# A change to a kernel

A Trainium2 kernel in raw Bass. Each change is traced through the code before it is run; then its result is given, and at the end why.

## The inputs

From the reference program:

~~~python
D_MODEL = 1024
BATCH = 1
SEQ = 256
DEPTH = 1
DEC_BATCH = 8
DEC_SEQ = 4
PAST_LEN = 2048
PAGE_SIZE = 128
D_MIX = D_MODEL
GLA_WIDTH = D_MIX // 2
GLA_HEADS = 4
GLA_DV = GLA_WIDTH // GLA_HEADS
GLA_KDIM = GLA_WIDTH // 2
GLA_DK = GLA_KDIM // GLA_HEADS
GLA_LOWRANK = 16
GLA_NORMALIZER = 16.0
HGRN_WIDTH = D_MIX - GLA_WIDTH
HGRN_EXPAND = 128
HGRN_HEADS = HGRN_WIDTH // HGRN_EXPAND
HGRN_DK = HGRN_EXPAND
HGRN_FDIM = HGRN_HEADS * HGRN_DK
HGRN_DV = HGRN_WIDTH // HGRN_HEADS
D_IN = 2 * GLA_KDIM + 2 * GLA_WIDTH + GLA_LOWRANK + 2 * HGRN_FDIM + 2 * HGRN_WIDTH
CHUNK = 64
N_EXPERTS = 32
TOP_K = 4
D_FF = D_MODEL
SWIGLU_LIMIT = 7.0
SWIGLU_ALPHA = 1.702
MOE_BLOCK = 128
PLE_DIM = 256
EPS = 1e-6
kernel_name = 'hymba_gla_hgrn2_moe_ple_step'
_drawn_inputs = setup_inputs
def setup_inputs(seed: int = 0) -> dict:
    key = jax.random.key(seed)
    ks = jax.random.split(key, 25)
    f32 = jnp.float32
    def nrm(k, shape, scale):
        return jax.random.normal(k, shape, f32) * scale
    return {
        'x_prompt': nrm(ks[0], (BATCH, SEQ, D_MODEL), 1.0),
        'x_sample': nrm(ks[1], (DEC_BATCH, DEC_SEQ, D_MODEL), 1.0),
        'p_prompt': nrm(ks[2], (DEPTH, BATCH, SEQ, PLE_DIM), 1.0),
        'p_sample': nrm(ks[3], (DEPTH, DEC_BATCH, DEC_SEQ, PLE_DIM), 1.0),
        'state_gla': nrm(ks[4], (DEPTH, DEC_BATCH, GLA_HEADS, GLA_DK, GLA_DV), 0.5),
        'state_hgrn': nrm(ks[5], (DEPTH, DEC_BATCH, HGRN_HEADS, HGRN_DK, HGRN_DV), 0.5),
        'g_mix': 1.0 + nrm(ks[6], (DEPTH, D_MODEL), 0.1),
        'w_in': nrm(ks[7], (DEPTH, D_MODEL, D_IN), D_MODEL ** -0.5),
        'w_gk2': nrm(ks[8], (DEPTH, GLA_LOWRANK, GLA_KDIM), GLA_LOWRANK ** -0.5),
        'b_gk2': nrm(ks[9], (DEPTH, GLA_KDIM), 0.1),
        'gn_gla': 1.0 + nrm(ks[10], (DEPTH, GLA_DV), 0.1),
        'lb_logits': nrm(ks[11], (DEPTH + 1, HGRN_FDIM), 0.1),
        'gn_hgrn': 1.0 + nrm(ks[12], (DEPTH, HGRN_DV), 0.1),
        'w_out': nrm(ks[13], (DEPTH, D_MIX, D_MODEL), D_MIX ** -0.5),
        'g_ffn': 1.0 + nrm(ks[14], (DEPTH, D_MODEL), 0.1),
        'w_router': nrm(ks[15], (DEPTH, D_MODEL, N_EXPERTS), D_MODEL ** -0.5),
        'b_router': nrm(ks[16], (DEPTH, N_EXPERTS), 0.01),
        'w_gu': nrm(ks[17], (DEPTH, N_EXPERTS, D_MODEL, 2 * D_FF), D_MODEL ** -0.5),
        'b_gu': nrm(ks[18], (DEPTH, N_EXPERTS, 2 * D_FF), 0.02),
        'w_dn': nrm(ks[19], (DEPTH, N_EXPERTS, D_FF, D_MODEL), D_FF ** -0.5),
        'b_dn': nrm(ks[20], (DEPTH, N_EXPERTS, D_MODEL), 0.02),
        'g_ple': 1.0 + nrm(ks[21], (DEPTH, D_MODEL), 0.1),
        'w_ple_gate': nrm(ks[22], (DEPTH, D_MODEL, D_MODEL), D_MODEL ** -0.5),
        'w_ple_proj': nrm(ks[23], (DEPTH, PLE_DIM, D_MODEL), PLE_DIM ** -0.5),
        'g_final': 1.0 + nrm(ks[24], (D_MODEL,), 0.1),
    }
def setup_inputs(seed=0):
    import zlib
    import numpy as np
    out = dict(_drawn_inputs(seed))
    spreads = {}
    factors = {'b_gu': 6.013, 'b_dn': 6.925, 'g_ple': 3.56}
    for name, (base, spread) in spreads.items():
        noise = np.random.default_rng([zlib.crc32(name.encode()), seed]).standard_normal(out[name].shape)
        drawn = base * np.exp(spread * noise) if base else spread * noise
        out[name] = __import__('jax').numpy.asarray(drawn.astype(out[name].dtype))
    for name, factor in factors.items():
        out[name] = (out[name] * factor).astype(out[name].dtype)
    return out
~~~

## The kernel

This version passes the check below. Parts that the changes do not touch are left out, as marked.

~~~python
from contextlib import ExitStack
import concourse.bass as bass
from concourse import mybir
F32 = mybir.dt.float32
I32 = mybir.dt.int32
U32 = mybir.dt.uint32
ALU = mybir.AluOpType
ACT = mybir.ActivationFunctionType
AX_X = mybir.AxisListType.X
P = 128
BANK = 512
EPS = 1e-6
SLOTS = 64
# ... lines 14 to 17 left out
class Links:
    def __init__(self, eng, sem, base=0):
        self.eng, self.sem, self.base, self.n = eng, sem, base, 0
    def add(self, ins):
        self.n += 1
        ins.then_inc(self.sem, 1)
    def wait(self):
        self.eng.wait_ge(self.sem, self.base + self.n)
def build(nc, io, out):
    D = io["x_prompt"].shape[2]
    L = io["x_prompt"].shape[1]
    SB, SL = io["x_sample"].shape[:2]
    S = SB * SL
    T = L + S
    E = io["w_router"].shape[2]
# ... lines 33 to 37 left out
    KD = D // P
    KF = FF // P
    TT = L // P
    NT = TT + 1
# ... lines 42 to 49 left out
    tiles = [(t * P, P) for t in range(TT)] + [(L, S)]
# ... lines 51 to 60 left out
    NG = len(group_cols)
    Z_Q1, Z_K1, Z_Q2, Z_F2, Z_V, Z_I2, Z_G1, Z_G2 = 0, 2, 4, 8, 12, 16, 20, 24
    NZ = NG * G
    WSLOTS = 4
    UNITS = KD + KF // 2
    UCOLS = 2 * FF
    assert 2 * FF == 2 * D
    with ExitStack() as ctx:
        def sb(name, shape, dt=F32):
            return ctx.enter_context(nc.sbuf_tensor(name, shape, dt))
        def sem(name):
            return ctx.enter_context(nc.semaphore(name))
        ring = sb("ring", [P, UNITS * UCOLS])
# ... lines 74 to 115 left out
        y2 = [blk[:, (4 + 2 * i) * bc:(6 + 2 * i) * bc] for i in range(2)]
        assert 8 * bc <= WSLOTS * KD * P and KF == KD and bc == BANK == D // 2 == FF // 2
        tok = sb("tok", [P, NT, D])
        hT = sb("hT", [P, KD, T])
        aT = sb("aT", [P, KD, T])
# ... lines 121 to 134 left out
        squares = tok[:].rearrange("p t d -> p (t d)")[:, 0:KD * T].rearrange("p (c t) -> p c t", t=T)
        pgt = blk[:, 0:2 * T].rearrange("p (i t) -> p i t", t=T)
        fin = blk[:, 2 * T:(2 + KD) * T].rearrange("p (c t) -> p c t", t=T)
# ... lines 138 to 141 left out
        rcol = sb("rcol", [P, NT])
        rinv = sb("rinv", [P, T])
        lnbuf = sb("lnbuf", [P, T])
        ident = sb("ident", [P, P])
        ones = sb("ones", [P, P])
# ... lines 147 to 154 left out
        eps = sb("eps", [P, 1])
# ... lines 156 to 189 left out
        ps = ctx.enter_context(nc.psum_tensor("ps", [P, 8, BANK], F32))
# ... lines 191 to 208 left out
        sq_ready = sem("sq_ready")
        ss_ready = sem("ss_ready")
        act_link = sem("act_link")
        rinv_ready = sem("rinv_ready")
# ... lines 213 to 218 left out
        w_loaded = [sem(f"w_loaded{i}") for i in range(WSLOTS)]
# ... lines 220 to 261 left out
        rc_done = sem("rc_done")
        rc_copied = sem("rc_copied")
# ... lines 264 to 266 left out
        xg_ready = sem("xg_ready")
        pg_scaled = sem("pg_scaled")
        h3_ready = sem("h3_ready")
        fin_ready = sem("fin_ready")
# ... lines 271 to 280 left out
        u_used = sem("u_used")
# ... lines 282 to 291 left out
        hid_ready = sem("hid_ready")
        hT_done = sem("hT_done")
        hT_copied = sem("hT_copied")
        yr_copied = sem("yr_copied")
        st_done = sem("st_done")
# ... lines 297 to 302 stand in the diff
        ov_xT_done = sem("ov_xT_done")
        ov_xT_copied = sem("ov_xT_copied")
        ov_gu_done = sem("ov_gu_done")
        ov_gate = sem("ov_gate")
        ov_chain = sem("ov_chain")
        ov_sig = sem("ov_sig")
        ov_hid = sem("ov_hid")
        ov_hT_done = sem("ov_hT_done")
        ov_hT_copied = sem("ov_hT_copied")
        ov_y_done = sem("ov_y_done")
        ov_y_copied = sem("ov_y_copied")
        ov_st_done = sem("ov_st_done")
# ... lines 315 to 321 stand in the diff
        out_stored = sem("out_stored")
        block = ctx.enter_context(nc.Block())
        LOOP_G = 5
# ... lines 325 to 331 stand in the diff
        PAIRS_E = E // 2
        CB_ALL = (PAIRS_E - 1) * (KD // 2)
        U_ALL = E * UNITS
        def unit_src(e, c):
# ... lines 336 to 339 left out
        def unit_dst(c):
            v = ring[:, c * UCOLS:(c + 1) * UCOLS]
# ... lines 342 to 345 left out
        def overflow_blocks(eng, most, body, after=None):
            n = eng.alloc_register(f"blocks_{eng.engine.name}")
            eng.reg_mov(n, 0)
            with eng.If(most > SLOTS):
# ... lines 350 to 358 left out
        def _(sp):
            cols = [(io["w_in"], c0 + j * P) for c0 in group_cols for j in range(G)]
            cols += [(io["w_out"], j * P) for j in range(KD)]
            def load_cols(i):
                w, c0 = cols[i]
                if i >= WSLOTS:
                    last = i - WSLOTS
                    if last < NZ:
                        sp.wait_ge(z_done, last + 1)
                    else:
                        sp.wait_ge(h_done, last - NZ + 1)
                sp.dma_start(wst[:, i % WSLOTS], w[0, :, c0:c0 + P].rearrange("(c p) n -> p c n", p=P)) \
                    .then_inc(w_loaded[i % WSLOTS], 16)
# ... lines 372 to 375 left out
            def load_state(u):
                sp.dma_start(states[u], state_dram(io["state_gla"], io["state_hgrn"], u)).then_inc(state_loaded[u], 16)
# ... lines 378 to 382 left out
            sp.wait_ge(att_done, HEADS)
# ... lines 384 to 387 left out
            sp.wait_ge(s_ready, 1)
            sp.dma_start(out[2][0, 0].rearrange("(u h) k v -> (h k) u v", h=2), s_hist[:, 0:PAIRS, NCH - 1, :]) \
                .then_inc(sp_stored, 16)
            sp.dma_start(out[3][0, 0].rearrange("h k v -> k h v"), s_hist[:, PAIRS:KU, NCH - 1, :]).then_inc(sp_stored, 16)
            for h in range(HEADS):
                if h in LATE_HEADS:
                    load_cols(NZ + LATE_HEADS.index(h))
                if h >= GH or h % 2 == 1:
                    u = h // 2 if h < GH else h - GH + PAIRS
                    sp.wait_ge(su_used, h + 1)
                    sp.dma_start(state_dram(out[4], out[5], u), states[u]).then_inc(s0_stored, 16)
            sp.wait_ge(su_done, HEADS)
            sp.dma_start(b_dn[0:E, :], io["b_dn"][0]).then_inc(bdn_loaded, 16)
            sp.wait_ge(o_ready, HEADS)
            sp.wait_ge(sp_stored, 16 * 2)
            sp.wait_ge(s0_stored, 16 * KU)
            for c in range(UNITS):
                if c < KD - WSLOTS:
                    load_cols(NZ + WSLOTS + c)
                sp.dma_start(unit_dst(c), unit_src(0, c)).then_inc(u_loaded[c], 16)
            for e in range(1, E):
                for c in range(UNITS):
                    sp.wait_ge(u_used, (e - 1) * UNITS + c + 1)
                    sp.dma_start(unit_dst(c), unit_src(e, c)).then_inc(u_loaded[c], 16)
            most = most_rows(sp)
            def load_block(n, e, j):
                sp.wait_ge(u_used, U_ALL)
                sp.wait_ge(ov_sel, n * 2 + 1)
                for c in range(UNITS):
                    sp.dma_start(unit_dst(c), unit_src(e, c)).then_inc(u_loaded[c], 16)
            def reload_last(n):
                sp.wait_ge(ov_added, n * KD)
                sp.dma_start(unit_dst(UNITS - 1), unit_src(E - 1, UNITS - 1)).then_inc(u_loaded[UNITS - 1], 16)
            overflow_blocks(sp, most, load_block, reload_last)
            for c in range(KD // 2):
# ... lines 423 to 435 stand in the diff
            lk.add(pool.memset(ident[:], 0.0))
            lk.add(pool.memset(ones[:], 1.0))
            lk.add(pool.memset(reset[:], 1.0))
            lk.add(pool.memset(maskf, 1.0))
            lk.add(pool.memset(seqmask[:], 1.0))
            lk.add(pool.memset(eps[:], EPS))
            lk.add(pool.memset(bgu[:], 0.0))
            lk.add(pool.iota(iota_i, pattern=[[1, BLOCKS * SLOTS]], base=1, channel_multiplier=0))
            lk.wait()
            pool.affine_select(out=ident[:], in_=ident[:], compare_op=ALU.not_equal, fill=1.0, base=0,
                               pattern=[[-1, P]], channel_multiplier=1).then_inc(consts_ready, 1)
            pool.dma_start(bgu[0:E, :], io["b_gu"][0]).then_inc(bgu_loaded, 16)
            pool.affine_select(out=upper[:], in_=ones[:], compare_op=ALU.is_gt, fill=0.0, base=0,
                               pattern=[[1, P]], channel_multiplier=-1).then_inc(consts_ready, 1)
            pool.memset(reset[:, 0:L].rearrange("p (n c) -> p n c", c=CHUNK)[:, :, 0:1], 0.0).then_inc(consts_ready, 1)
            pool.memset(reset[:, L:T].rearrange("p (n c) -> p n c", c=SL)[:, :, 0:1], 0.0).then_inc(consts_ready, 1)
            lk.add(pool.affine_select(out=maskf, in_=maskf, compare_op=ALU.is_ge, fill=0.0, base=0,
                                      pattern=[[1, P + 32]], channel_multiplier=-1))
            lk.wait()
# ... lines 455 to 457 left out
            lk.wait()
# ... lines 459 to 462 left out
            lk.wait()
# ... lines 464 to 466 left out
            for j in range(4):
                pool.dma_start(smask[j * S:(j + 1) * S, :], seqmask[:]).then_inc(smask_loaded, 16)
# ... lines 469 to 480 left out
            for h in range(HEADS):
# ... lines 482 to 485 left out
                pool.tensor_tensor(vmask[0:S, h % 2], tok[0:S, TT, h * P:(h + 1) * P].unsqueeze(1).to_broadcast([S, SB, P]),
                                   seqmask[0:S, :].unsqueeze(2).to_broadcast([S, SB, P]), ALU.mult).then_inc(vm_ready, 1)
            pool.wait_ge(ss_ready, 2)
            pool.memset(tok[32:64, TT, :], 0.0).then_inc(tok_zeroed, 1)
            pool.wait_ge(tok_zeroed, 1)
            pool.memset(tok[64:P, TT, :], 0.0).then_inc(tok_zeroed, 1)
        @block.scalar
        def _(act):
            lk = Links(act, act_link)
            act.dma_start(tok[:, 0:TT, :], io["x_prompt"][0].rearrange("(t p) d -> p t d", p=P)).then_inc(x_loaded, 16)
            act.dma_start(tok[0:S, TT, :], io["x_sample"].rearrange("b l d -> (b l) d")).then_inc(x_loaded, 16)
# ... lines 497 to 506 left out
            act.dma_start(b_rt[:], io["b_router"][0:1, :].to_broadcast([P, E])).then_inc(small_loaded, 16)
            act.dma_start(p_tok[:, 0:TT, :], io["p_prompt"][0, 0].rearrange("(t p) d -> p t d", p=P)).then_inc(ple_loaded, 16)
            act.dma_start(p_tok[0:S, TT, :], io["p_sample"][0].rearrange("b l d -> (b l) d")).then_inc(ple_loaded, 16)
            act.dma_start(w_pp[:], io["w_ple_proj"][0].rearrange("(c p) n -> p c n", p=P)).then_inc(ple_loaded, 16)
            for c in range(0, KD, 2):
# ... lines 512 to 517 stand in the diff
                lk.wait()
                act.activation(rinv[to], lnbuf[to], ACT.Exp, scale=-0.5).then_inc(rinv_ready, 1)
            act.wait_ge(xT_copied_v, KD // 2)
            act.wait_ge(xT_copied_a, KD // 2)
            act.activation(squares, hT[:], ACT.Square).then_inc(sq_ready, 1)
            act.wait_ge(consts_ready, 11)
            inv_rms(0)
            act.wait_ge(lb_ready, 1)
            act.activation(lbt[:, 1:3], lbt[:, 1:3], ACT.Exp).then_inc(lb_exp, 1)
            act.wait_ge(r1_done, 1)
            act.copy(r1T[:], ps[0:RANK, 7, 0:T]).then_inc(r1_copied, 1)
            act.wait_ge(gs_bias, 1)
            lk.add(act.activation(gs[:, 2], gs[:, 1], ACT.Exp, scale=-1.0))
            lk.wait()
            act.activation(gs[:, 2], gs[:, 2], ACT.Ln, bias=ones[:, 0:1], scale=1.0).then_inc(gs_exp, 1)
            def copy_groups(g0, g1):
                with act.Fori(g0, g1) as g:
                    for j in range(G):
                        act.wait_ge(z_done, g * G + (j + 1))
                        act.copy(z[:, bass.ds(g * G + j, 1), :], ps[:, j:j + 1, 0:T]).then_inc(z_copied, 1)
# ... lines 538 to 543 left out
            act.activation(lam[:, PAIRS:KU, :], lam[:, PAIRS:KU, :], ACT.Ln).then_inc(lnf_ready, 1)
            act.wait_ge(cum_ready, 1)
            act.activation(e_b, cum, ACT.Exp).then_inc(e_ready, 1)
            act.wait_ge(d1_ready, 1)
            act.activation(e_q, lam, ACT.Exp).then_inc(e_ready, 1)
            act.activation(e_k, lam, ACT.Exp, scale=-1.0).then_inc(e_ready, 1)
            copy_groups(3, 4)
            act.wait_ge(d3_ready, 1)
            act.activation(e_end, lam, ACT.Exp).then_inc(e_ready, 1)
# ... lines 553 to 555 left out
            def copy_late(i, bank):
                act.wait_ge(z_done, LATE + i + 1)
                act.copy(z[:, LATE + i, :], ps[:, bank, 0:T]).then_inc(z_copied, 1)
# ... lines 559 to 563 left out
            def heads_rinv(i):
# ... lines 565 to 567 left out
                lk.wait()
                act.activation(a, a, ACT.Exp, scale=-0.5).then_inc(orinv_ready, 1)
            for h in range(HEADS):
                act.wait_ge(o_done, h + 1)
                act.copy(o_raw[:, h, :], ps[:, 4, 0:T]).then_inc(o_copied, 1)
# ... lines 573 to 581 left out
            for c in range(KD):
                act.wait_ge(h_ready, c + 1)
                act.activation(squares[:, c, :], hT[:, c, :], ACT.Square).then_inc(sq_ready, 1)
            inv_rms(1)
            act.wait_ge(rc_done, 1)
            act.copy(rcol[:, 0:TT], ps[:, 1, 0:TT * P:P]).then_inc(rc_copied, 1)
            act.copy(rcol[0:S, TT:NT], ps[0:S, 1, TT * P:TT * P + 1]).then_inc(rc_copied, 1)
            act.wait_ge(rc_copied, 2)
            for t, (t0, n) in enumerate(tiles):
                act.wait_ge(xn_done, t + 1)
                act.activation(tok[0:n, t, :], ps[0:n, 2 + 2 * t:4 + 2 * t, :].rearrange("p b n -> p (b n)"), ACT.Copy,
                               scale=rcol[0:n, t:t + 1]).then_inc(xn_copied, 1)
            act.wait_ge(pk_ready, 1)
            act.activation(pk[:], pk[:], ACT.Exp).then_inc(pk_exp, 1)
            act.wait_ge(gateT_done, 1)
            act.copy(gateT[0:E, :], ps[0:E, 0, 0:T]).then_inc(gateT_copied, 1)
            def copy_gathered(g, j):
                act.wait_ge(xg_done, QUAD * g + j + 1)
                bank = XG_BANK[j] if g == 0 else 2
                act.copy(xsT[g % 2][:, 2 * j:2 * j + 2].rearrange("p c x s -> p (c x s)"), ps[:, bank, :]).then_inc(xs_copied, 1)
# ... lines 602 to 608 stand in the diff
            for e in range(E):
                if e:
                    copy_rows(e - 1)
                act.wait_ge(gate_ready, e + 1)
                act.activation(sbuf, gbuf, ACT.Sigmoid, scale=SWIGLU_ALPHA).then_inc(sigm_ready, 1)
                act.wait_ge(hT_done, e + 1)
                act.copy(hidT, ps[:, 3, :]).then_inc(hT_copied, 1)
                if e + QUAD < E:
                    copy_gathered(e // QUAD + 1, e % QUAD)
                if e % 2 == 1:
                    act.wait_ge(st_done, e // 2 + 1)
                    act.copy(selT[:], ps[:, 3, 0:T]).then_inc(st_copied, 1)
                if e < KD:
                    act.wait_ge(pp_done, e + 1)
                    act.copy(acc[:, e, :], ps[:, 4, 0:T]).then_inc(pp_copied, 1)
            copy_rows(E - 1)
            most = most_rows(act)
            def extra_block(n, e, j):
                act.wait_ge(ov_xs_done, n + 1)
                act.copy(xrow, ps[:, 2, :]).then_inc(ov_xs_copied, 1)
                act.wait_ge(ov_xT_done, n + 1)
                act.copy(xsel, ps[:, 3, :]).then_inc(ov_xT_copied, 1)
                act.wait_ge(ov_gate, n + 1)
                act.activation(sbuf, gbuf, ACT.Sigmoid, scale=SWIGLU_ALPHA).then_inc(ov_sig, 1)
                act.wait_ge(ov_hT_done, n + 1)
                act.copy(hidT, ps[:, 4, :]).then_inc(ov_hT_copied, 1)
                act.wait_ge(ov_st_done, n + 1)
                act.copy(selT1, ps[:, 4, 0:T]).then_inc(ov_st_copied, 1)
                act.wait_ge(ov_y_done, n + 1)
                act.copy(yrow, ps[:, 5, :]).then_inc(ov_y_copied, 1)
                act.wait_ge(ov_added, n * KD + KD)
            overflow_blocks(act, most, extra_block)
            for c in range(KD // 2):
# ... lines 642 to 647 stand in the diff
                if c:
                    act.wait_ge(h3_ready, c)
# ... lines 650 to 663 stand in the diff
                return pe.matmul(o, lhsT, rhs, start=start, stop=stop, skip_group_check=True)
            pe.wait_ge(consts_ready, 2)
            pe.wait_ge(x_loaded, 32)
            for c in range(KD):
                for t, (t0, n) in enumerate(tiles):
                    ins = pe.transpose(ps[:, c, t0:t0 + n], tok[0:n, t, c * P:(c + 1) * P], ident[0:n, 0:n])
# ... lines 670 to 672 left out
            pe.transpose(ps[:, 1, 0:NV], vec_rows[:], ident[0:NV, 0:NV]).then_inc(vec_done, 1)
            def project_chunk(j, a):
                for c in range(KD):
                    if a is acc and j == 0:
                        pe.wait_ge(xg0_ready, c + 1)
                    ins = mm(ps[:, j, 0:T], wst[:, j, c, :], a[:, c, :], c == 0, c == KD - 1)
# ... lines 679 to 681 left out
            for j in range(G):
                pe.wait_ge(w_loaded[j], 16)
                project_chunk(j, acc)
                if j == 0:
                    pe.wait_ge(sq_ready, 1)
                    for c in range(KD):
                        ins = mm(ps[:, SUM_BANK[0], 0:T], ones[:], squares[:, c, :], c == 0, c == KD - 1)
                    ins.then_inc(ss_ready, 1)
                if j == G - 2:
                    pe.wait_ge(r1w_loaded, 32)
                    pe.wait_ge(norm_ready, KD)
                    pe.wait_ge(rinv_ready, 1)
# ... lines 694 to 700 left out
            with pe.Fori(1, LOOP_G) as g:
                for j in range(G):
                    pe.wait_ge(w_loaded[j], 16 * (g + 1))
# ... lines 704 to 712 left out
            def project_late(i, bank):
                pe.wait_ge(w_loaded[i % G], 16 * (LOOP_G + i // G + 1))
# ... lines 715 to 774 left out
            def head_sums(h):
# ... lines 776 to 780 left out
                mm(ps[:, h % 4, 0:T], ones[:], osq[:, h, :], True, True).then_inc(oss_ready, 1)
# ... lines 782 to 851 left out
            def rinv_columns(bank):
                for t, (t0, n) in enumerate(tiles):
                    ins = pe.transpose(ps[0:n, bank, t * P:t * P + E], rinv[0:E, t0:t0 + n], ident[0:E, 0:E])
                ins.then_inc(rc_done, 1)
            rinv_columns(1)
            pe.wait_ge(memb_ready, 1)
            pe.wait_ge(rc_copied, 2)
# ... lines 859 to 898 left out
            def combine_half(p, half):
                pe.wait_ge(yr_copied, 4 * p + 4)
                pe.wait_ge(st_copied, p + 1)
                if 4 * p + 2 * half:
                    pe.wait_ge(rows_added, 4 * p + 2 * half)
                if half:
                    pe.wait_ge(yr_copied, 4 * p + 6)
# ... lines 906 to 909 left out
            def bias(e):
# ... lines 911 to 913 left out
            def gate_up(e, c):
# ... lines 915 to 921 left out
                ins.then_inc(u_used, 1)
            for c in range(4):
                gather_chunk(0, c)
            for e in range(E):
# ... lines 926 to 945 left out
                if e:
                    pe.wait_ge(yr_copied, 2 * e)
                if e >= 2:
                    pe.wait_ge(rows_added, 2 * (e - 2) + 1)
                for c in range(KF // 2):
                    pe.wait_ge(u_loaded[KD + c], 16 * e + 16)
                    for k in range(2):
                        kc = 2 * c + k
                        x0 = (kc % (KF // 2)) * P + (kc // (KF // 2)) * SLOTS
                        w0 = (KD + c) * UCOLS + k * D
                        ins = halves(5, hidT[:, x0:x0 + SLOTS], ring[:, w0:w0 + BANK], ring[:, w0 + BANK:w0 + D],
                                     kc == 0, kc == KF - 1)
                    ins.then_inc(u_used, 1)
                    if c == 1 and e % 2 == 1:
                        pe.wait_ge(selg_ready, g + 1)
                        for t, (t0, m) in enumerate(tiles):
                            ins = pe.transpose(ps[:, 3, t0:t0 + m], selg[0:m, t, j - 1:j + 1, :].rearrange("p a s -> p (a s)"),
                                               ident[0:m, 0:m])
                        ins.then_inc(st_done, 1)
                    if c == 2 and e < KD:
                        if e:
                            pe.wait_ge(pp_copied, e)
                        for k in range(PLE // P):
                            ins = mm(ps[:, 4, 0:T], w_pp[:, k, e * P:(e + 1) * P], pT[:, k, :], k == 0, k == PLE // P - 1)
                        ins.then_inc(pp_done, 1)
                if e < KD:
# ... lines 972 to 978 stand in the diff
                for t, (t0, m) in enumerate(tiles):
                    ins = halves(2, sel[0:m, t, 0, :], tok[0:m, t, 0:D // 2], tok[0:m, t, D // 2:D], t == 0, t == NT - 1)
                ins.then_inc(ov_xs_done, 1)
                for b in range(2):
                    halves(b, ehot[:], bgu[:, b * FF:b * FF + BANK], bgu[:, b * FF + BANK:(b + 1) * FF], True, False)
                pe.wait_ge(ov_xs_copied, n + 1)
                for c in range(KD // 2):
                    ins = pe.transpose(ps[:, 3, c * P:(c + 1) * P], xrow[:, c * P:(c + 1) * P], ident[:])
                ins.then_inc(ov_xT_done, 1)
                pe.wait_ge(ov_xT_copied, n + 1)
                for c in range(KD):
                    x0 = (c % (KD // 2)) * P + (c // (KD // 2)) * SLOTS
                    pe.wait_ge(u_loaded[c], n * 16 + (16 * E + 16))
                    for b in range(2):
                        w0 = c * UCOLS + b * FF
                        ins = halves(b, xsel[:, x0:x0 + SLOTS], ring[:, w0:w0 + BANK], ring[:, w0 + BANK:w0 + FF], False, c == KD - 1)
# ... lines 995 to 1004 left out
                for c in range(KF // 2):
                    pe.wait_ge(u_loaded[KD + c], n * 16 + (16 * E + 16))
                    for k in range(2):
                        kc = 2 * c + k
                        x0 = (kc % (KF // 2)) * P + (kc // (KF // 2)) * SLOTS
                        w0 = (KD + c) * UCOLS + k * D
                        ins = halves(5, hidT[:, x0:x0 + SLOTS], ring[:, w0:w0 + BANK], ring[:, w0 + BANK:w0 + D],
# ... lines 1012 to 1015 left out
                for c in range(KD):
                    if c:
                        pe.wait_ge(ov_added, n * KD + c)
                    r = slice((c // (KD // 2)) * SLOTS, (c // (KD // 2) + 1) * SLOTS)
                    x0 = (c % (KD // 2)) * P
# ... lines 1021 to 1070 stand in the diff
            for c in range(1, KD, 2):
                dve.wait_ge(xT_done, c + 1)
                dve.tensor_copy(hT[:, c, :], ps[:, c, 0:T]).then_inc(xT_copied_v, 1)
            dve.wait_ge(vec_done, 1)
            dve.tensor_copy(vecT[:], ps[:, 1, 0:NV]).then_inc(vec_copied, 1)
            dve.wait_ge(vec_copied, 1)
            for c in range(KD):
# ... lines 1078 to 1081 left out
                dve.tensor_scalar(acc[:, c, :], hT[:, c, :], vecT[:, V_MIX + c:V_MIX + c + 1], None, ALU.mult).then_inc(xg0_ready, 1)
            l0, l1 = vecT[:, V_LB:V_LB + HH], vecT[:, V_LB + HH:V_LB + 2 * HH]
            lk.add(dve.tensor_tensor(lbt[:, 0], l0, l1, ALU.max))
            lk.wait()
# ... lines 1086 to 1088 left out
            dve.wait_ge(rinv_ready, 1)
            for c in range(KD):
                dve.tensor_tensor(aT[:, c, :], acc[:, c, :], rinv[:], ALU.mult).then_inc(norm_ready, 1)
            for j in range(G):
                dve.wait_ge(z_done, j + 1)
                dve.tensor_tensor(z[:, j, :], ps[:, j, 0:T], rinv[:], ALU.mult).then_inc(z_copied, 1)
# ... lines 1095 to 1097 left out
            lk.wait()
            dve.scalar_tensor_tensor(gs[:, 1], gs[:, 0], -1.0, gs[:, 0], ALU.mult, ALU.max).then_inc(gs_bias, 1)
            dve.wait_ge(gs_exp, 1)
            lk.add(dve.scalar_tensor_tensor(gs[:, 0], gs[:, 0], 0.0, gs[:, 2], ALU.min, ALU.subtract))
            lk.wait()
# ... lines 1103 to 1105 left out
            lk.wait()
            lk.add(dve.reciprocal(lbt[:, 3], lbt[:, 3]))
            lk.wait()
            lk.add(dve.tensor_tensor(lbt[:, 4], lbt[:, 1], lbt[:, 3], ALU.mult))
            lk.wait()
            lk.add(dve.tensor_scalar(lbt[:, 5], lbt[:, 4], -1.0, 1.0, ALU.mult, ALU.add))
            lk.wait()
# ... lines 1113 to 1119 left out
            lk.wait()
            dve.tensor_scalar(f2, lam[:, PAIRS:KU, :], -1.0, 1.0, ALU.mult, ALU.add).then_inc(forget_ready, 1)
# ... lines 1122 to 1146 left out
            lk.wait()
# ... lines 1148 to 1157 left out
            for t, (t0, n) in enumerate(tiles):
# ... lines 1159 to 1167 left out
                if t == 0:
# ... lines 1169 to 1171 left out
                    dve.tensor_tensor(i2, i2, acc[:, 0:G, :], ALU.mult).then_inc(v_ready, 1)
            for t, (t0, n) in enumerate(tiles):
                dve.wait_ge(vt_done, t + 1)
                dve.tensor_copy(tok[0:n, t, :], ps[0:n, 2 * t:2 * t + 2, :].rearrange("p b n -> p (b n)")).then_inc(v_copied, 1)
            dve.wait_ge(consts_ready, 11)
            for h in range(HEADS):
# ... lines 1178 to 1180 left out
                dve.copy_predicated(att[0:S, h, L:T], maski[0:S, P:P + S], ps[0:S, h % 4, L:T]).then_inc(att_masked, 1)
# ... lines 1182 to 1209 left out
            def sample_state(h):
                u = h // 2 if h < GH else h - GH + PAIRS
                st = states[u]
                if h >= GH or h % 2 == 0:
                    lk.add(dve.tensor_tensor(st, st, dec[:, u, NCH:NCH + SB].unsqueeze(2).to_broadcast([P, SB, P]), ALU.mult))
                    lk.wait()
# ... lines 1216 to 1219 left out
            def head_norm(h):
# ... lines 1221 to 1223 left out
                lk.wait()
                dve.tensor_tensor(acc[:, h, :], o_raw[:, h, :], z[:, Z_G1 + h, :], ALU.mult).then_inc(o_ready, 1)
            for h in range(HEADS):
                sample_state(h)
                if h == GH - 1:
# ... lines 1229 to 1231 left out
                    lk.wait()
# ... lines 1233 to 1239 left out
            for c in range(KD):
# ... lines 1241 to 1243 left out
                dve.tensor_scalar(aT[:, c, :], hT[:, c, :], vecT[:, V_FFN + c:V_FFN + c + 1], None, ALU.mult).then_inc(xg_ready, 1)
            dve.wait_ge(lg_done, 1)
            dve.wait_ge(rinv_ready, 2)
            dve.tensor_tensor(lgs, ps[0:E, 1, 0:T], rinv[0:E, :], ALU.mult).then_inc(lgs_ready, 1)
# ... lines 1248 to 1251 left out
            lk.wait()
            for t, (t0, n) in enumerate(tiles):
                lk.add(dve.max(top8[0:n, t, :], logit[0:n, t, :]))
            lk.wait()
# ... lines 1256 to 1259 left out
            lk.wait()
            lk.add(dve.tensor_scalar(idxf[:], idx8[:, :, 0:TOPK], 1.0, None, ALU.add))
            lk.wait()
# ... lines 1263 to 1265 left out
            lk.wait()
# ... lines 1267 to 1269 left out
            lk.wait()
            lk.add(dve.reciprocal(psum_k[:, :, 1:2], psum_k[:, :, 0:1]))
            lk.wait()
            lk.add(dve.tensor_tensor(pk[:], pk[:], psum_k[:, :, 1:2].to_broadcast([P, NT, TOPK]), ALU.mult))
            lk.wait()
            lk.add(dve.tensor_tensor(gated.rearrange("p t k e -> p (t k) e"), onehot.rearrange("p t k e -> p (t k) e"),
                                     pk[:].rearrange("p t k -> p (t k)").unsqueeze(2).to_broadcast([P, NT * TOPK, E]), ALU.mult))
            lk.wait()
# ... lines 1278 to 1283 left out
            lk.wait()
            lk.add(dve.tensor_reduce(cnt_f[:, E:E + 1], cnt_f[:, 0:E], AX_X, ALU.max))
            lk.wait()
# ... lines 1287 to 1291 left out
            def hot(e):
                dve.tensor_copy(ehot[:], ident[:, e:e + 1].to_broadcast([P, SLOTS])).then_inc(ehot_ready, 1)
            def add_half(p, half):
                k = 4 * p + 2 * half
                if k:
                    dve.wait_ge(rows_added, k)
                dve.wait_ge(cb_done, k + 1)
                a = hT[:, 4 * half + 2:4 * half + 4, :]
                dve.tensor_tensor(a, a, ps[:, CB_BANK[2]:CB_BANK[2] + 2, 0:T], ALU.add).then_inc(rows_added, 1)
                dve.wait_ge(cb_done, k + 2)
                a = hT[:, 4 * half:4 * half + 2, :]
                dve.tensor_tensor(a, a, ps[:, CB_BANK[0]:CB_BANK[0] + 2, 0:T], ALU.add).then_inc(rows_added, 1)
            lk.wait()
# ... lines 1305 to 1307 left out
            for e in range(E):
                if e % QUAD == 0:
# ... lines 1310 to 1314 left out
                    dve.tensor_tensor(selg[:], sel[:], gate_e[:, :, e:e + QUAD].unsqueeze(3).to_broadcast([P, NT, QUAD, SLOTS]),
                                      ALU.mult).then_inc(selg_ready, 1)
# ... lines 1317 to 1320 left out
                dve.wait_ge(u_used, e * UNITS + KD)
# ... lines 1322 to 1325 left out
                dve.scalar_tensor_tensor(ubuf, ubuf, 1.0, gbuf, ALU.add, ALU.mult).then_inc(up_ready, 1)
                dve.wait_ge(up_ready, 2 * e + 2)
                dve.wait_ge(sigm_ready, e + 1)
                dve.tensor_tensor(ubuf, ubuf, sbuf, ALU.mult).then_inc(hid_ready, 1)
                if e + 1 < E:
# ... lines 1331 to 1336 stand in the diff
                dve.wait_ge(hid_ready, E)
                dve.wait_ge(rows_added, CB_ALL)
                dve.wait_ge(st_done, PAIRS_E)
                slot = iota1[:, bass.ds(j * SLOTS, SLOTS)]
                dve.tensor_tensor(sel[:, :, 0, :], slot.unsqueeze(1).to_broadcast([P, NT, SLOTS]),
                                  rankp[:, :, bass.ds(e, 1)].to_broadcast([P, NT, SLOTS]), ALU.is_equal).then_inc(ov_chain, 1)
                dve.wait_ge(ov_chain, n * 4 + 1)
                dve.tensor_copy(ehot[:], ident[:, bass.ds(e, 1)].to_broadcast([P, SLOTS])).then_inc(ov_sel, 1)
                for a, b, m in ((0, TT, P), (TT, NT, S)):
                    ins = dve.tensor_tensor(selg[0:m, a:b, 0:2, :], sel[0:m, a:b, 0, :].unsqueeze(2).to_broadcast([m, b - a, 2, SLOTS]),
                                            gate_e[0:m, a:b, bass.ds(e, 1)].unsqueeze(2).to_broadcast([m, b - a, 2, SLOTS]),
                                            ALU.mult)
# ... lines 1349 to 1353 left out
                dve.scalar_tensor_tensor(ubuf, ubuf, 1.0, gbuf, ALU.add, ALU.mult).then_inc(ov_chain, 1)
                dve.wait_ge(ov_chain, n * 4 + 3)
                dve.wait_ge(ov_sig, n + 1)
                dve.tensor_tensor(ubuf, ubuf, sbuf, ALU.mult).then_inc(ov_hid, 1)
# ... lines 1358 to 1365 left out
            for m in range(KD // 2):
                dve.wait_ge(cb_done, CB_ALL + m + 1)
                a = hT[:, 2 * m:2 * m + 2, :]
                b = LAST_BANK[m]
                dve.tensor_tensor(a, a, ps[:, b:b + 2, 0:T], ALU.add).then_inc(rows_added, 1)
                dve.wait_ge(rows_added, CB_ALL + m + 1)
# ... lines 1372 to 1377 stand in the diff
                lk.wait()
                dve.tensor_tensor(hT[:, c, :], hT[:, c, :], pgt[:, c % 2], ALU.add).then_inc(h3_ready, 1)
# ... lines 1380 to 1396 stand in the diff
def kernel(**inputs):
    import numpy as np
    import concourse.bacc as bacc
    from concourse.bass_utils import run_bass_kernel_spmd
    nc = bacc.Bacc("TRN2", target_bir_lowering=False, num_devices=1)
    arrays, io = {}, {}
    for name in _INS:
        a = np.ascontiguousarray(inputs[name])
        arrays[f"in_{name}"] = a
        io[name] = nc.dram_tensor(f"in_{name}", a.shape, mybir.dt.from_np(a.dtype), kind="ExternalInput").ap()
# ... lines 1407 to 1409 left out
    out = [nc.dram_tensor(f"out_{i}", tuple(s), F32, kind="ExternalOutput").ap() for i, s in enumerate(shapes)]
# ... lines 1411 to 1413 left out
~~~

## The check

Each version is built for the chip and then run in the instruction-level simulator with its race detector on. The run must end, and the outputs must be finite and agree with the reference within bounds. A version can fail by a data race, a semaphore race, a deadlock, NaN or inf, wrong values, a read of memory that it has not written, or a refusal by the build. The simulator fills memory that was never written with NaN and refuses most reads of bytes that still belong to an earlier tile.

## Change 1, to the kernel above

~~~diff
--- before.py
+++ after.py
@@ -297,6 +297,8 @@
         st_copied = sem("st_copied")
         cb_done = sem("cb_done")
         rows_added = sem("rows_added")
+        last_copied = sem("last_copied")
+        sq_summed = sem("sq_summed")
         ov_sel = sem("ov_sel")
         ov_xs_done = sem("ov_xs_done")
         ov_xs_copied = sem("ov_xs_copied")
@@ -315,7 +317,6 @@
         ov_st_copied = sem("ov_st_copied")
         ov_cb_done = sem("ov_cb_done")
         ov_added = sem("ov_added")
-        pg_loaded = sem("pg_loaded")
         pg_done = sem("pg_done")
         pg_sig = sem("pg_sig")
         out_copied = [sem(f"out_copied{t}") for t in range(NT)]
@@ -325,7 +326,8 @@
         LATE = LOOP_G * G
         LATE_HEADS = (0, 2, 3, 5)
         SQ_LAST = 1 + KD + KD // 2
-        SUM_BANK = (7, 0, 5, 5)
+        SUM_BANK = (7, 0, 7)
+        P_BANK = (0, 1, 5, 0, 1, 0, 1, 0)
         CB_BANK = (6, 7, 4, 5)
         LAST_BANK = (0, 6, 2, 4)
         XG_BANK = (2, 3, 6, 7)
@@ -423,13 +425,14 @@
                 sp.wait_ge(u_used, U_ALL - UNITS + c + 1)
                 sp.dma_start(ring[:, c * UCOLS:(c + 1) * UCOLS].rearrange("p (c n) -> p c n", c=2),
                              io["w_ple_gate"][0, 2 * c * P:(2 * c + 2) * P, :].rearrange("(c p) n -> p c n", p=P)) \
-                    .then_inc(pg_loaded, 16)
-            for t in range(TT):
-                sp.wait_ge(out_copied[t], 1)
-                sp.dma_start(out[0][0, t * P:(t + 1) * P, :], tok[:, t, :]).then_inc(out_stored, 16)
+                    .then_inc(w_loaded[c], 16)
+            for half in range(2):
+                sp.wait_ge(out_copied[1], half + 1)
+                sp.dma_start(out[0][0, P:2 * P, half * BANK:(half + 1) * BANK], tok[:, 1, half * BANK:(half + 1) * BANK]) \
+                    .then_inc(out_stored, 16)
             sp.wait_ge(out_copied[TT], 2)
             sp.dma_start(out[1].rearrange("b l d -> (b l) d"), tok[0:S, TT, :]).then_inc(out_stored, 16)
-            sp.wait_ge(out_stored, 16 * NT)
+            sp.wait_ge(out_stored, 16 * 5)
         @block.gpsimd
         def _(pool):
             lk = Links(pool, pool_link)
@@ -512,6 +515,7 @@
                 act.wait_ge(xT_done, c + 1)
                 act.copy(hT[:, c, :], ps[:, c, 0:T]).then_inc(xT_copied_a, 1)
             def inv_rms(k):
+                act.preload_act_table_set("natural_log_exp_and_others")
                 act.wait_ge(ss_ready, k + 1)
                 to, src = (slice(0, E), slice(E, 2 * E)) if k == 1 else (slice(0, P), slice(0, P))
                 lk.add(act.activation(lnbuf[to], ps[src, SUM_BANK[k], 0:T], ACT.Ln, bias=eps[src, 0:1], scale=1.0 / D))
@@ -602,7 +606,7 @@
             def copy_rows(e):
                 act.wait_ge(u_used, (e + 1) * UNITS)
                 to = y2[e // 2 % 2][(e % 2) * SLOTS:(e % 2 + 1) * SLOTS]
-                for half in range(2):
+                for half in range(2 if e < E - 1 else 1):
                     act.copy(to[:, half * BANK:(half + 1) * BANK], ps[half * SLOTS:(half + 1) * SLOTS, 5, :]).then_inc(yr_copied, 1)
             for j in range(QUAD):
                 copy_gathered(0, j)
@@ -642,6 +646,7 @@
                 act.wait_ge(rows_added, CB_ALL + c + 1)
                 act.activation(squares[:, 2 * c:2 * c + 2, :], hT[:, 2 * c:2 * c + 2, :], ACT.Square).then_inc(sq_ready, 1)
             inv_rms(2)
+            act.preload_act_table_set("sigmoid_and_others")
             for c in range(KD):
                 act.wait_ge(pg_scaled, c + 1)
                 act.activation(pgt[:, c % 2], pgt[:, c % 2], ACT.Sigmoid).then_inc(pg_sig, 1)
@@ -650,14 +655,22 @@
                     act.activation(squares[:, c - 1, :], hT[:, c - 1, :], ACT.Square).then_inc(sq_ready, 1)
             act.wait_ge(h3_ready, KD)
             act.activation(squares[:, KD - 1, :], hT[:, KD - 1, :], ACT.Square).then_inc(sq_ready, 1)
-            inv_rms(3)
-            act.wait_ge(rc_done, 2)
-            act.copy(rcol[:, 0:TT], ps[:, 1, 0:TT * P:P]).then_inc(rc_copied, 1)
-            act.copy(rcol[0:S, TT:NT], ps[0:S, 1, TT * P:TT * P + 1]).then_inc(rc_copied, 1)
-            act.wait_ge(rc_copied, 4)
-            act.activation(tok[:, 0, :], ps[:, 6:8, :].rearrange("p b n -> p (b n)"), ACT.Copy, scale=rcol[:, 0:1]) \
-                .then_inc(out_copied[0], 1)
+            act.preload_act_table_set("natural_log_exp_and_others")
+            act.wait_ge(ss_ready, 4)
+            lk.add(act.activation(rcol[:, 0:TT], ps[:, 5, 0:TT], ACT.Ln, bias=eps[:, 0:1], scale=1.0 / D))
+            lk.add(act.activation(rcol[0:S, TT:NT], ps[0:S, 5, TT:NT], ACT.Ln, bias=eps[0:S, 0:1], scale=1.0 / D))
+            lk.wait()
+            act.activation(rcol[:, 0:TT], rcol[:, 0:TT], ACT.Exp, scale=-0.5).then_inc(rinv_ready, 1)
+            act.activation(rcol[0:S, TT:NT], rcol[0:S, TT:NT], ACT.Exp, scale=-0.5).then_inc(rinv_ready, 1)
+            act.wait_ge(rinv_ready, 5)
+            for half in range(2):
+                act.activation(tok[:, 0, half * BANK:(half + 1) * BANK], ps[:, 6 + half, :], ACT.Copy, scale=rcol[:, 0:1]) \
+                    .then_inc(out_copied[0], 1)
             act.activation(tok[0:S, TT, 0:BANK], ps[0:S, 4, :], ACT.Copy, scale=rcol[0:S, TT:NT]).then_inc(out_copied[TT], 1)
+            for half in range(2):
+                act.wait_ge(out_copied[0], half + 1)
+                act.dma_start(out[0][0, 0:P, half * BANK:(half + 1) * BANK], tok[:, 0, half * BANK:(half + 1) * BANK]) \
+                    .then_inc(out_stored, 16)
         @block.tensor
         def _(pe):
             def mm(o, lhsT, rhs, start, stop):
@@ -972,7 +985,8 @@
                     pe.wait_ge(pp_copied, e + 1)
             most = most_rows(pe)
             def extra_block(n, e, j):
-                pe.wait_ge(yr_copied, 2 * E)
+                pe.wait_ge(yr_copied, 2 * E - 1)
+                pe.wait_ge(last_copied, 1)
                 pe.wait_ge(st_copied, PAIRS_E)
                 pe.wait_ge(rows_added, CB_ALL)
                 pe.wait_ge(ov_sel, n * 2 + 1)
@@ -1021,50 +1035,52 @@
                     mm(ps[:, 6, 0:T], yrow[r, x0:x0 + P], selT1[r, :], True, True).then_inc(ov_cb_done, 1)
                 pe.wait_ge(ov_added, n * KD + KD)
             overflow_blocks(pe, most, extra_block)
-            pe.wait_ge(yr_copied, 2 * E)
+            pe.wait_ge(yr_copied, 2 * E - 1)
             pe.wait_ge(st_copied, PAIRS_E)
             pe.wait_ge(rows_added, CB_ALL)
             for c in range(KD):
+                if c == KD // 2:
+                    pe.wait_ge(last_copied, 1)
                 ins = combine(PAIRS_E - 1, c, LAST_BANK[c // 2] + c % 2)
                 if c % 2:
                     ins.then_inc(cb_done, 1)
             def final_chunk(c):
-                if c == 0:
-                    pe.wait_ge(rinv_ready, 3)
-                pe.wait_ge(sq_ready, SQ_LAST + c + 1)
-                ins = mm(ps[:, SUM_BANK[3], 0:T], ones[:], squares[:, c, :], c == 0, c == KD - 1)
-                if c == KD - 1:
-                    ins.then_inc(ss_ready, 1)
                 pe.wait_ge(fin_ready, c + 1)
                 for t, (t0, n) in enumerate(tiles):
                     if t < TT or c < KD // 2:
                         b = (6, 2, 4)[t] + c // 4
                         pe.transpose(ps[0:n, b, (c % 4) * P:(c % 4 + 1) * P], fin[:, c, t0:t0 + n], ident[:])
-            pe.wait_ge(pg_loaded, 16 * (KD // 2))
-            pe.wait_ge(rows_added, CB_ALL + 1)
+            def final_sums(c, start, stop):
+                for t, (t0, n) in enumerate(tiles):
+                    ins = mm(ps[0:n, 5, t:t + 1], squares[:, c, t0:t0 + n], ones[:, 0:1], start and t == 0, stop)
+                return ins
             for c in range(KD):
                 if c >= 2:
-                    pe.wait_ge(pg_scaled, c - 1)
-                for i in range(KD):
-                    k = i
+                    pe.wait_ge(pg_scaled, (0, 0, 0, 1, 2, 4, 5, 6)[c])
+                for k in range(KD):
                     if c == 0:
-                        pe.wait_ge(xg_ready, KD + i + 1)
-                    ins = mm(ps[:, c % 2, 0:T], ring[:, k * D + c * P:k * D + (c + 1) * P], aT[:, k, :], i == 0, i == KD - 1)
+                        if k % 2 == 0:
+                            pe.wait_ge(w_loaded[k // 2], 16 * (NG + 3))
+                        pe.wait_ge(xg_ready, KD + k + 1)
+                    ins = mm(ps[:, P_BANK[c], 0:T], ring[:, k * D + c * P:k * D + (c + 1) * P], aT[:, k, :], k == 0, k == KD - 1)
                 ins.then_inc(pg_done, 1)
-                if c == 0:
-                    pe.wait_ge(sq_ready, SQ_LAST)
-                    for k in range(KD):
-                        ins = mm(ps[:, SUM_BANK[2], 0:T], ones[:], squares[:, k, :], k == 0, k == KD - 1)
-                    ins.then_inc(ss_ready, 1)
+                if c == 1:
+                    pe.wait_ge(sq_summed, 1)
+                    mm(ps[:, SUM_BANK[2], 0:T], ones[:], squares[:, 0, :], True, True).then_inc(ss_ready, 1)
                 if c >= 2:
+                    if c == 2:
+                        pe.wait_ge(rinv_ready, 3)
                     final_chunk(c - 2)
-            for c in range(KD - 2, KD):
-                final_chunk(c)
+            final_chunk(KD - 2)
             pe.wait_ge(pg_scaled, KD)
+            pe.wait_ge(sq_summed, KD - 1)
+            final_sums(0, True, False)
+            pe.wait_ge(sq_ready, SQ_LAST + KD)
+            final_sums(KD - 1, False, True).then_inc(ss_ready, 1)
+            final_chunk(KD - 1)
             for c in range(KD // 2, KD):
-                pe.transpose(ps[0:S, 0, (c % 4) * P:(c % 4 + 1) * P], fin[:, c, L:T], ident[:])
-            pe.wait_ge(rinv_ready, 4)
-            rinv_columns(1)
+                ins = pe.transpose(ps[0:S, 1, (c % 4) * P:(c % 4 + 1) * P], fin[:, c, L:T], ident[:])
+            ins.then_inc(rc_done, 1)
         @block.vector
         def _(dve):
             lk = Links(dve, chain)
@@ -1331,6 +1347,8 @@
                     hot(e + 1)
                 if e >= 2:
                     add_half(e // 2 - 1, e % 2)
+            dve.wait_ge(u_used, U_ALL)
+            dve.tensor_copy(y2[(PAIRS_E - 1) % 2][SLOTS:P, BANK:D], ps[SLOTS:P, 5, :]).then_inc(last_copied, 1)
             most = most_rows(dve)
             def extra_block(n, e, j):
                 dve.wait_ge(selg_ready, E // QUAD)
@@ -1372,6 +1390,14 @@
                 for k in (2 * m, 2 * m + 1):
                     dve.tensor_scalar(aT[:, k, :], hT[:, k, :], vecT[:, V_PLE + k:V_PLE + k + 1], None, ALU.mult) \
                         .then_inc(xg_ready, 1)
+            n_sq = 1 + KD
+            for a, b in ((0, 2), (4, 6)):
+                dve.wait_ge(sq_ready, n_sq + b // 2 + 1)
+                lk.add(dve.tensor_tensor(squares[:, a:a + 2, :], squares[:, a:a + 2, :], squares[:, b:b + 2, :], ALU.add))
+            lk.wait()
+            lk.add(dve.tensor_tensor(squares[:, 0:2, :], squares[:, 0:2, :], squares[:, 4:6, :], ALU.add))
+            lk.wait()
+            dve.tensor_tensor(squares[:, 0, :], squares[:, 0, :], squares[:, 1, :], ALU.add).then_inc(sq_summed, 1)
             def finish(c):
                 dve.wait_ge(pg_sig, c + 1)
                 lk.add(dve.tensor_tensor(pgt[:, c % 2], pgt[:, c % 2], acc[:, c, :], ALU.mult))
@@ -1380,17 +1406,27 @@
                 dve.wait_ge(h3_ready, c + 1)
                 dve.tensor_scalar(fin[:, c, :], hT[:, c, :], vecT[:, V_FIN + c:V_FIN + c + 1], None, ALU.mult) \
                     .then_inc(fin_ready, 1)
+            def add_square(c):
+                dve.wait_ge(sq_ready, SQ_LAST + c + 1)
+                if c > 1:
+                    dve.wait_ge(sq_summed, c)
+                dve.tensor_tensor(squares[:, 0, :], squares[:, 0, :], squares[:, c, :], ALU.add).then_inc(sq_summed, 1)
             dve.wait_ge(rinv_ready, 3)
             for c in range(KD):
                 dve.wait_ge(pg_done, c + 1)
-                dve.tensor_tensor(pgt[:, c % 2], ps[:, c % 2, 0:T], rinv[:], ALU.mult).then_inc(pg_scaled, 1)
+                dve.tensor_tensor(pgt[:, c % 2], ps[:, P_BANK[c], 0:T], rinv[:], ALU.mult).then_inc(pg_scaled, 1)
                 if c:
                     finish(c - 1)
+                if c > 2:
+                    add_square(c - 2)
             finish(KD - 1)
-            dve.wait_ge(rc_copied, 4)
-            dve.tensor_scalar(tok[:, 1, :], ps[:, 2:4, :].rearrange("p b n -> p (b n)"), rcol[:, 1:2], None, ALU.mult) \
-                .then_inc(out_copied[1], 1)
-            dve.tensor_scalar(tok[0:S, TT, BANK:D], ps[0:S, 0, :], rcol[0:S, TT:NT], None, ALU.mult).then_inc(out_copied[TT], 1)
+            add_square(KD - 2)
+            dve.wait_ge(rinv_ready, 5)
+            dve.wait_ge(rc_done, 2)
+            for half in range(2):
+                dve.tensor_scalar(tok[:, 1, half * BANK:(half + 1) * BANK], ps[:, 2 + half, :], rcol[:, 1:2], None, ALU.mult) \
+                    .then_inc(out_copied[1], 1)
+            dve.tensor_scalar(tok[0:S, TT, BANK:D], ps[0:S, 1, :], rcol[0:S, TT:NT], None, ALU.mult).then_inc(out_copied[TT], 1)
 _INS = ["x_prompt", "x_sample", "p_prompt", "p_sample", "state_gla", "state_hgrn", "g_mix", "w_in", "w_gk2", "b_gk2",
         "gn_gla", "lb_logits", "gn_hgrn", "w_out", "g_ffn", "w_router", "b_router", "w_gu", "b_gu", "w_dn", "b_dn",
         "g_ple", "w_ple_gate", "w_ple_proj", "g_final"]
~~~

### Trace

1. Hunks in diff order, with T=288, KD=8, TT=2, S=32, E=32, UNITS=12.
   - Two new semaphores, `last_copied` and `sq_summed`; `pg_loaded` goes.
   - `SUM_BANK` becomes (7,0,7); `P_BANK` is new.
   - SP: gate weights now count on `w_loaded[c]`; it stores tile 1 in halves plus the sample tile, with the final wait at 16*5.
   - ACT: table preloads; the last `copy_rows` does one half; final sums are read from bank 5 into `rcol`; tile 0 is copied and stored in halves.
   - PE: new waits for `last_copied`; gate banks follow `P_BANK`; `final_sums` goes to bank 5; the sample tail goes to bank 1.
   - DVE: copies the last half of y2, sums squares pairwise, adds squares one by one, writes tile 1 in halves.

2. `w_loaded` counts. NZ=28 (Z_G2=24 plus G=4), so NG=7 and `cols` holds 36 loads, nine per slot, 144. The gate load makes 160, and PE waits `16 * (NG + 3)` = 160. Are old and new increments ordered? SP issues the gate load after `u_used >= U_ALL - UNITS + c + 1`, which PE raises long after the projections consumed the ninth load. No mixed increments.

3. Last y2 half. For e=31, ACT writes `y2[1][64:128, 0:512]` from `ps[0:64,5]`; DVE writes `[64:128, 512:1024]` from `ps[64:128,5]`. Both follow `u_used` 384. Can the two bank-5 reads collide? They lie in quadrants 0-1 and 2-3, and the Trainium skill's PSUM page says different quadrants of one bank may be accessed together. `yr_copied` now ends at 63; the largest wait in `combine_half` is 4*14+6=62, and the final ones ask 63. In the last combine, c=4..7 waits `last_copied`, and bank 5 is overwritten only at c=7 (LAST_BANK 4+1). An overflow block also waits for it. The old contents of y2[1] belonged to pair 13, whose combine precedes the `cb_done` values DVE met in `add_half(14, 1)`. This copy is ordered.

4. Pairwise squares. ACT raises `sq_ready` to 10..13. DVE waits 9+1+1=11 for squares 0..3 and 9+3+1=13 for 4..7. The two adds are disjoint, followed by `lk.wait()` before each dependent add. `sq_summed` reaches 1; PE sums squares 0 into bank 7 with start true and raises `ss_ready` to 3. Bank 7's last DVE read was m=1, covered by `xg_ready` 16. The removed `rows_added, CB_ALL + 1` guarded bank 0; `xg_ready` 9 comes after DVE's wait for that same value, so it replaces it.

5. Gate banks (0,1,5,0,1,0,1,0) against waits (0,0,0,1,2,4,5,6).
   - c=2 uses bank 5, free since m=3, covered by `xg_ready` 16.
   - c=3 reuses bank 0 of c=0 and needs 1.
   - c=4 needs 2, c=5 needs 4 (bank 0 of c=3), c=6 needs 5, c=7 needs 6.
   All match. PE's `rinv_ready` 3 precedes `final_chunk(0)`, so the ACT read of bank 7 is over before later transposes reach it.

6. Does the chain lock up? At c=2 PE finishes the gate matmul before waiting `fin_ready` 1; DVE supplies it in its c=1 trip, needing `pg_done` 2. In a middle trip, c=5, PE wants `pg_scaled` 4 and then `fin_ready` 4; of PE, DVE's c=4 trip needs only `pg_done` 5. At the end, `add_square(6)` wants `sq_ready` 20, which ACT raises after `h3_ready` 7. `sq_summed` goes 1 plus six adds, 7, equal to `KD - 1`. No cycle appears.

7. Reuse of squares. ACT rewrites squares 0 only after `inv_rms(2)` met `ss_ready` 3, after PE's read. `add_square(1)` waits 15, squares 0 and 1 present; `add_square(2)` waits `sq_summed` 2. Correct through 6.

8. `final_sums`. Start is true only at c=0, t=0: bits of bank 5 clear in four quadrants and column 0 is written. Columns 1 and 2 find clear bits and overwrite. The second call adds squares 7. By the PSUM page's rule for disjoint columns this accumulates correctly. `pg_scaled` KD frees bank 5 from DVE first. ACT's Ln of columns 0..1 and of `[0:32]` column 2 read written data after `ss_ready` 4.

9. What orders the output copies against the transposes? PE's tail is:
   `final_sums(KD - 1, False, True).then_inc(ss_ready, 1)`
   `final_chunk(KD - 1)`
   then four sample transposes into bank 1, the last raising `rc_done` to 2.
   `final_chunk(7)` has, for t=0, b = 6 + 7//4 = 7, columns 384..511 of bank 7. It is issued after the matmul that raises `ss_ready` to 4.

10. ACT side: `act.wait_ge(ss_ready, 4)`, two Ln, `lk.wait()`, two Exp, `act.wait_ge(rinv_ready, 5)`, then for half=1 it reads `ps[:, 6 + half, :]`, all of bank 7. Increments 4 and 5 of `rinv_ready` come from those same two Exp instructions. So everything ACT knows of PE stops at `ss_ready` 4.

11. Might another edge cover it? The hunk removes `act.wait_ge(rc_done, 2)`, which formerly stood behind all PE work; ACT has no replacement. Its `h3_ready` KD wait concerns DVE, and `fin_ready` 8 is raised after that point. DVE does write `dve.wait_ge(rc_done, 2)` before banks 1..3, but ACT does not wait on DVE there. PE finishing matmuls in order does not help, since the signal sits on an earlier matmul. The read of bank 7 columns 384..511 is therefore unordered with the PE write, same bank and all quadrants. Bank 6 and bank 4 are last written by chunk 3, before `ss_ready` 4, and are sound.

12. Remaining places. `out_stored` gets two ACT stores and three SP stores, 80 = 16*5. Writing `tok` over `squares` follows `ss_ready` 4 on ACT, and `rinv_ready` 5 on DVE. Sample halves come from bank 4 and bank 1, with DVE covered by `rc_done`. The Trainium skill does not say how a preload call is built; the set it names for Ln and Exp holds both.

13. Weighing: one fault was found, present on every schedule as a missing edge: ACT's half=1 copy of bank 7 against `final_chunk(KD - 1)`. Timing may let the value come out right, but nothing orders the pair, and the race detector is expected to report it before any value comparison.

Verdict before the run: it fails with a data race (chance of passing: 5 in 100).

### Result

The version failed with a data race.

~~~text
PsumBankConflict: PSUM bank conflict (core 0): Activation READ(ps) and the earlier PE WRITE(ps) both use PSUM bank 7, partitions 0-31, and nothing orders them: the earlier instruction is PE instruction #2855 and engine Activation is only synchronized with PE instructions through #2854.
Prior Instruction I-5722 :  PE Matmult wait:S[fin_ready]>=8 out=[dt.float32@ps_set+3968:[[4096, 128], [1, 128]]] in=[dt.float32@ident_set:[[128, 128], [1, 128]], dt.float32@wst_set+2592:[[4096, 128], [1, 128]]] start_tensor_calc=True stop_tensor_calc=True is_transpose=True tile_size=(128, 128) tile_position=(0, 0) 
Current Instruction I-1790 : ACT Activation out=[dt.float32@tok_set+512:[[3072, 128], [1, 512]]] in=[dt.float32@ps_set+3584:[[4096, 128], [1, 512]], 0, dt.float32@rcol_set:[[3, 128], [1, 1]], 0] func=ActivationFunctionType.Copy  update:S[out_copied0]++1
~~~

## Trying a fix

Steps 9 to 11 found it: I-5722, a transpose after `fin_ready` 8, is `final_chunk(KD - 1)`, PE #2855; I-1790 is ACT's half=1 copy, synchronized only through #2854, the `ss_ready` matmul. That copy needs `rc_done` 2; half 0, on bank 6, does not.

~~~diff
--- before.py
+++ after.py
@@ -665,4 +665,6 @@
             act.wait_ge(rinv_ready, 5)
             for half in range(2):
+                if half:
+                    act.wait_ge(rc_done, 2)
                 act.activation(tok[:, 0, half * BANK:(half + 1) * BANK], ps[:, 6 + half, :], ACT.Copy, scale=rcol[:, 0:1]) \
                     .then_inc(out_copied[0], 1)
~~~

The last sample transpose raises `rc_done` to 2 after every write to bank 7, so the half=1 copy is ordered behind them. PE waits for nothing from ACT after `ss_ready` 4, so no cycle arises, and no count changes. The sample copy from bank 4 only moves later. DVE already waits for the same value before banks 1 to 3. The remaining risk is a fault in the final DVE copies or a value error that the conflict hid. Chance of passing: 93 in 100.

The patched version passed the check.

The run confirms that the half=1 copy, once it waits for `rc_done` 2, is ordered behind the bank-7 transposes, and that no further fault shows under this check; the patched version was not run on a chip. The patch cures the fault and keeps the half=0 copy free of the wait. It gives up some overlap: the sample copy from bank 4 and both ACT stores stand behind the wait, though bank 4 and tile 0's first half do not need it.

## Why change 1 failed

A semaphore increment on a TensorE matmul vouches for that matmul and those before it, not for later ones: the Trainium skill's TensorE page says matmuls complete in program order. Before the change, ACT's wait for `rc_done` 2 stood behind all PE work and protected these reads.

A chip has the same hazard: the Trainium skill's PSUM page says the hardware does not arbitrate, and an overlap on one bank and quadrant raises `PSUM_COLLISION`, with wrong data mostly read. Whether the two would overlap in time was not run.

The trace in hindsight. Steps 9 to 11 decided it and hold: "everything ACT knows of PE stops at `ss_ready` 4". Step 2's NG=7 and nine loads per slot rest on left-out lines that define `G` and `group_cols`; the printed 16*(NG + 3) = 160 agrees with them. The patched version adds one wait, for half=1 only, and alters nothing else. Its pass bears out, under this check, what the trace says of `last_copied` on the main path, the `P_BANK` waits, the `sq_summed` chain and the column sums in bank 5. Whether an overflow block ran is not shown.

To carry over. When a signal is moved earlier in a PE stream and a consumer's later wait is removed, list every PSUM bank and quadrant that consumer still reads and check that its remaining waits order each read, directly or through another engine, after the last PE write there that comes before the read.
